# A change to a kernel

A Trainium2 kernel in Tile. Each change is traced through the code before it is run; then its result is given, and at the end why.

## The inputs

From the reference program:

~~~python
D_MODEL = 2048
BATCH = 1
SEQ = 512
DEPTH = 1
GRID_W = 64
CTX_LEN = 256
RWKV_WIDTH = 1024
RWKV_HEAD = 64
RWKV_HEADS = RWKV_WIDTH // RWKV_HEAD
LORA = 64
GN_EPS = 64e-5
ATT_WIDTH = D_MODEL - RWKV_WIDTH
HEAD_DIM = 64
N_HEADS = ATT_WIDTH // HEAD_DIM
KV_HEADS = 4
GROUP = N_HEADS // KV_HEADS
KV_WIDTH = KV_HEADS * HEAD_DIM
WINDOW = 128
BLOCK = 128
ROPE_THETA = 10000.0
NORM_EPS = 1e-6
SHIFT_COLS = 3 * RWKV_WIDTH + 4 * LORA
IN_COLS = SHIFT_COLS + RWKV_WIDTH + ATT_WIDTH + 2 * KV_WIDTH + ATT_WIDTH
kernel_name = "hymba_rwkv7_swa_prefix_dit_block"
_first_inputs = setup_inputs
_narrow_inputs = setup_inputs
~~~

The reference program's inputs, by name, type and shape:

~~~text
x: float32 [1, 512, 2048]
c: float32 [1, 2048]
ctx: float32 [1, 256, 2048]
c_ctx: float32 [2048]
w_ada: float32 [1, 2048, 6144]
b_ada: float32 [1, 6144]
norm_g: float32 [1, 2048]
w_in: float32 [1, 2048, 6912]
mu_shift: float32 [1, 3328]
w0: float32 [1, 2, 1024]
w2: float32 [1, 2, 64, 1024]
a0: float32 [1, 2, 1024]
a2: float32 [1, 2, 64, 1024]
k_k: float32 [1, 1024]
k_a: float32 [1, 1024]
r_k: float32 [1, 16, 64]
ln_x_g: float32 [1, 1024]
ln_x_b: float32 [1, 1024]
q_norm_g: float32 [1, 64]
k_norm_g: float32 [1, 64]
sink: float32 [1, 16]
w_out: float32 [1, 2048, 2048]
~~~

## The kernel

This version passes the check below. Parts that the changes do not touch are left out, as marked.

~~~python
import math
from itertools import chain, islice
from contextlib import ExitStack
import numpy as np
import concourse.bass as bass
import concourse.tile as tile
from concourse import mybir
from concourse._compat import with_exitstack
F32 = mybir.dt.float32
F32R = mybir.dt.float32r
I32 = mybir.dt.int32
BF16 = mybir.dt.bfloat16
AF = mybir.ActivationFunctionType
ALU = mybir.AluOpType
AX = mybir.AxisListType
PSUM = bass.MemoryType.PSUM
DRAM = bass.MemoryType.DRAM
D = 2048
L = 512
C = 256
T = L + C
# ... lines 22 to 28 stand in the diff
    t, lw = [], []
    for d in range(2):
        lw.append(("lwa", d, np.concatenate([lw0 + 64 * d + np.arange(64), la0 + 64 * d + np.arange(64)])))
    for p in range(8):
        t.append(("k", p, k0 + 128 * p + ar))
# ... lines 34 to 44 left out
    for p in range(8):
        t.append(("za", p, za0 + 128 * p + ar))
    return t
COLS = col_tiles()
NT = len(COLS)
# ... lines 50 to 55 stand in the diff
    c["ident"] = np.eye(128, dtype=f)
    bo = np.zeros((128, 128), f)
    bo[:64, :64] = 1
    bo[64:, 64:] = 1
    c["bones"] = bo
# ... lines 61 to 66 left out
            m[64 * h:64 * h + 64, d, 1] = (s <= t) if d == 0 else (s >= t)
    c["mar"] = m.reshape(128, 256)
# ... lines 69 to 88 stand in the diff
    rot = np.zeros((128, 128), f)
    for h in range(8):
# ... lines 91 to 96 left out
    rows = np.repeat(np.arange(L // 64), 64).astype(f)
    cols = np.tile(np.arange(64), L // 64).astype(f)
    inv = f(10000.0) ** (-np.arange(16, dtype=f) / f(16))
    ar, ac = rows[:, None] * inv, cols[:, None] * inv
    ang = np.concatenate([ar, ar, ac, ac], -1)
    c["cos"] = np.tile(np.cos(ang).T, (2, 1)).astype(f)
    c["sin"] = np.tile(np.sin(ang).T, (2, 1)).astype(f)
    i = np.arange(128)[:, None]
    j = np.arange(128)[None, :]
# ... lines 106 to 112 stand in the diff
    g = {k: np.asarray(v) for k, v in i.items()}
    o = {}
    x = np.concatenate([g["x"][0], g["ctx"][0]], 0)
    o["xh"] = x.reshape(6, 128, KC, 128).transpose(2, 1, 0, 3).reshape(KC, 128, T)
    o["cc"] = np.stack([g["c"][0], g["c_ctx"]], -1).reshape(KC, 128, 2).transpose(1, 0, 2)
# ... lines 118 to 129 left out
    par.append(np.tile(g["q_norm_g"][0], 2)[:, None])
    par.append(np.tile(g["k_norm_g"][0], 2)[:, None])
    par.append(np.broadcast_to(g["sink"][0], (128, 16)))
    o["par"] = np.concatenate(par, 1)
    wz = np.stack([g["w2"][0], g["a2"][0]], 1).reshape(2, 2, 64, 8, 128)
    o["wz"] = wz.transpose(3, 2, 0, 1, 4).reshape(8, 64, 512)
    o["wo"] = g["w_out"][0].reshape(KC, 128, KC, 128).transpose(2, 1, 0, 3)
    c = constants()
# ... lines 138 to 143 stand in the diff
for _n, _w in (("mu", 26), ("bsc", 16), ("bsh", 16), ("bga", 16), ("g", 16), ("k_k", 8), ("k_a", 8), ("r_k", 8), ("ln_g", 8),
               ("ln_b", 8), ("a0", 16), ("w0", 16), ("qg", 1), ("kg", 1), ("sink", 16)):
# ... lines 146 to 148 left out
class Body:
# ... lines 150 to 152 left out
    def pool(self, name, stack=None, **kw):
        kw.setdefault("bufs", 1)
        kw.setdefault("reuse_waits", "tile")
        return (stack or self.ctx).enter_context(self.tc.tile_pool(name=name, **kw))
    def t(self, pool, shape, tag, dt=F32, nm=None, **kw):
        self.n += 1
        return pool.tile(list(shape), dt, tag=tag, name=f"{nm or tag}_{self.n}", **kw)
    def run(self):
        nc = self.nc
        self.const_pool = self.pool("const", side="left")
        self.dram = self.pool("scr", space=DRAM, reuse_waits="pool")
# ... lines 164 to 166 left out
    def setup(self):
        nc, a = self.nc, self.a
        cp = self.const_pool
        self.kon = {}
        w = a["kon"].shape[1]
        kon = self.t(cp, (128, w), "kon")
# ... lines 173 to 178 left out
        self.ident = self.kon["ident"]
# ... lines 180 to 189 left out
        v.tensor_scalar(self.b1, self.par["bsc"], 1.0, None, ALU.add)
        v.tensor_scalar(self.h1, self.par["k_a"], 0.5, None, ALU.mult)
        v.tensor_scalar(self.h2, self.par["k_a"], -0.5, 1.0, ALU.mult, ALU.add)
        v.tensor_scalar(self.ha0, self.par["a0"], 0.5, None, ALU.mult)
# ... lines 194 to 201 stand in the diff
        self.dak = [self.t(d, (128, T), f"dak{p}") for p in range(2)]
        self.dav = [self.t(d, (128, T), f"dav{p}") for p in range(2)]
        self.dmix = [self.t(d, (128, L), f"dmix{p}") for p in range(16)]
        self.dlw = [self.t(d, (128, T), f"dlw{p}") for p in range(2)]
        self.dqf = [self.t(d, (128, L), f"dqf{p}") for p in range(8)]
# ... lines 207 to 213 left out
        for _ in range(3):
# ... lines 215 to 219 left out
    def split(self, src, pool, n):
        nc = self.nc
        hi = self.t(pool, (128, n), "whi", F32R, bufs=self.nw)
        lo = self.t(pool, (128, n), "wlo", F32R, bufs=self.nw)
# ... lines 224 to 226 left out
    def phase_a(self):
# ... lines 228 to 231 left out
        keep = self.pool("keep", es, side="left")
        self.ctx_es = ExitStack()
        xctx = self.pool("xctx", self.ctx_es, side="right")
        self.xh, self.xl, self.ch, self.cl = [], [], [], []
        self.xlat, self.xctx = xlat, xctx
        for kc in range(KC):
            self.xh.append(self.t(xlat, (128, L), f"xh{kc}", F32R))
            self.ch.append(self.t(xctx, (128, C), f"ch{kc}", F32R))
        self.lws = [[(self.t(keep, (128, L), f"lwl{d}{i}", F32R), self.t(xctx, (128, C), f"lwc{d}{i}", F32R))
                     for i in range(2)] for d in range(2)]
        es2 = ExitStack()
# ... lines 243 to 248 stand in the diff
        e1 = ExitStack()
# ... lines 250 to 260 stand in the diff
        self.ctx_es.close()
        es2.close()
        self.stage, self.nsh = self.pool("stage2", es, side="left"), 1
        e1 = ExitStack()
# ... lines 265 to 276 stand in the diff
        nc, a = self.nc, self.a
# ... lines 278 to 281 left out
        wk = self.pool("atw", e1, side="right")
        pq = self.pool("psT", e1, space=PSUM)
        self.npt = 2
        part = [self.t(mp, (128, L), f"pa{j}") for j in range(KC)]
        mh, ml, pending = [], [], []
        def halves(x):
            hi, lo = self.t(mp, (128, L), "mh", F32R, bufs=12), self.t(mp, (128, L), "ml", F32R, bufs=12)
            nc.vector.tensor_copy(hi, x)
            nc.any.tensor_tensor(lo, x, hi.bitcast(F32), ALU.subtract)
# ... lines 291 to 299 stand in the diff
            elif h < 3:
                nc.vector.tensor_tensor(part[j], acc, part[j], ALU.add)
            else:
                t = self.t(self.fk, (128, L), "ot", bufs=2)
                nc.vector.tensor_tensor(t, acc, part[j], ALU.add)
                o = self.t(self.fk, (128, L), "oo", bufs=2)
                nc.scalar.activation(o, t, AF.Identity, scale=self.gcol[:, j:j + 1])
                pending.append((j, o))
        def finish():
            j, o = pending.pop(0)
            xt = self.t(self.fk, (128, L), "xr", bufs=2)
            nc.scalar.dma_start(out=xt, in_=a["xh"][j][:, 0:L])
            pt = self.t(pq, (128, 512), "pt", bufs=2)
# ... lines 313 to 321 left out
        self.halves, self.mh = halves, mh
        self.fill = self.gemm(range(KC), range(4), a["wo"], lambda j: self.t(pa, (128, 512), "acc", bufs=2), mms, end,
                              apart=True)
        self.nfilled = 0
        self.attend(wk, pq)
        e1.close()
# ... lines 328 to 337 stand in the diff
        e1.close()
        es.close()
    def lockstep(self):
# ... lines 341 to 346 left out
        sc = self.t(lp, (128, KC, 32), "sc")
# ... lines 348 to 355 left out
        ident = self.ident
# ... lines 357 to 359 left out
        for kc in range(KC):
# ... lines 361 to 372 left out
        ada, s2, xt, wts = {}, {}, {}, {}
        for n, w in (("ada", 256), ("pt", 512)):
            self.t(pp, (128, w), n)
        accl = [self.t(pp, (128, 512), f"accl{j}") for j in range(NLOCK)]
        accc = [self.t(pp, (128, 512), f"accc{j}") for j in range(NLOCK // 2)]
        accc = [accc[j // 2][:, 256 * (j % 2):256 * (j % 2) + 256] for j in range(NLOCK)]
# ... lines 379 to 411 left out
        def turn(kc, i):
            if kc >= KC:
                return
            y, t0, nt = xk[kc][i]
            yv = y.rearrange("p (t c) -> p t c", t=nt)
            nc.vector.tensor_tensor(yv, yv, rstd[:, t0:t0 + nt].unsqueeze(2).to_broadcast([128, nt, 128]), ALU.mult)
            pt = self.t(pp, (128, 512), "pt")[:, :128 * nt]
            for t in range(nt):
                nc.tensor.transpose(pt[:, 128 * t:128 * t + 128], y[:, 128 * t:128 * t + 128], ident)
            xt = self.t(lp, (128, L), "xt", bufs=3)[:, :128 * nt]
            nc.scalar.activation(xt, pt, AF.Identity, scale=s2[kc][:, i:i + 1], bias=s2[kc][:, 2 + i:3 + i])
            hi, lo, pool, tag = ((self.xh, self.xl, self.xlat, "xl"), (self.ch, self.cl, self.xctx, "cl"))[i]
# ... lines 424 to 426 left out
        for kc in range(2):
            for pc in range(4):
                ada_part(kc, pc)
# ... lines 430 to 432 left out
            turn(0, i)
# ... lines 434 to 441 stand in the diff
                    ada_part(kc + 2, 2 * j + 1)
                elif j == 2:
                    mods(kc + 2)
            weights(kc + 2)
        for j in range(NLOCK):
            self.evac(j, accl[j], accc[j])
        es.close()
    def mms(self, pl, pc, hi, lo, kc, cstart=None):
# ... lines 450 to 464 stand in the diff
        raw, parts = [], []
# ... lines 466 to 477 left out
        for i, (j, h) in enumerate(groups):
            load(i + self.nwf - 1)
            part(i + 1)
            if apart or h == hs[0]:
                acc = begin(j)
# ... lines 483 to 493 stand in the diff
                    self.t(ps, (128, 256), "pc") if j < NCTX else None)
        def end(j, acc, h):
            self.evac(j, *acc)
            self.done.add(COLS[j][:2])
        return self.gemm(js, range(4), self.a["wt"], begin,
                         lambda acc, hi, lo, kc, first, last: self.mms(*acc, hi, lo, kc), end)
    def run_fill(self, n):
        for _ in range(n):
            next(self.fill, None)
    def evac(self, j, pl, pc):
        nc = self.nc
        kind, i, _ = COLS[j]
# ... lines 506 to 520 left out
        if kind == "lwa":
            nc.scalar.activation(o[0:64, :], o[0:64, :], AF.Tanh)
            nc.sync.dma_start(out=self.dlw[i], in_=o)
            for m in range(2):
# ... lines 525 to 527 left out
                for st, sl in zip(self.lws[i][m], (slice(0, L), slice(L, T))):
                    nc.scalar.copy(st, w[:, sl])
                    nc.vector.tensor_tensor(st[64:128], w[64:128, sl], st[64:128].bitcast(F32), ALU.subtract)
            return
        dst = {"k": self.dk, "v": self.dv, "ak": self.dak, "av": self.dav, "q": self.dq, "r": self.dr,
# ... lines 533 to 550 stand in the diff
        ntt = n // 128
        gen = lambda nm: self.t(wk, (128, 512), "g", bufs=self.ngen, nm=nm)
# ... lines 553 to 567 stand in the diff
            nc.sync.dma_start(out=w[64 * h:64 * h + 64], in_=self.a["wz"][p])
        s.whi = self.t(wk, (128, 512), "wzh", F32R)
        s.wlo = self.t(wk, (128, 512), "wzl", F32R)
        nc.scalar.copy(s.whi, w)
        nc.gpsimd.tensor_tensor(s.wlo, w, s.whi.bitcast(F32), ALU.subtract)
# ... lines 573 to 577 left out
        for t in range(ntt):
            nc.tensor.matmul(pn[:, 2 * t:2 * t + 2], lhsT=sq[:, 128 * t:128 * t + 128], rhs=self.sel2, start=True,
                             stop=True)
        ssq = self.t(wk, (128, 8), "ssq")[:, :2 * ntt]
        nc.vector.tensor_scalar(ssq, pn[:, 0:2 * ntt], 1e-24, None, ALU.max)
        yield
# ... lines 584 to 593 stand in the diff
        nc.vector.scalar_tensor_tensor(s.kk, s.k, kkp, pk[:, :n], ALU.mult, ALU.mult)
        yield
    def pipeline(self, units, wk, ps, nfill):
        n = len(units)
        pr = None
        st = {}
        nar = self.nar
        left = nfill
        for i in range(n + 2):
            if i < n:
                p, seg = units[i]
                need = {("r", p)} if seg else {("k", p), ("v", p)}
                while not need <= self.done:
                    self.run_fill(1)
                    left -= 1
            m = left // (n + 2 - i)
            left -= m
            def scan():
                u = st.pop(i - 2)
                yield from self.scan(u, wk, ps)
                if u.seg == 2:
                    yield from self.rwkv_out(u.p, u.pr, wk, ps)
            def prep():
                nonlocal pr
                p, seg = units[i]
                if seg < 2:
                    pr = type("Pair", (), {})()
# ... lines 621 to 626 stand in the diff
            parts = [("solve", key, chain(self.solve(st[i - 1], wk, ps), self.levels(st[i - 1], wk, ps))
                      if 0 < i <= n else no())]
            if nar > 2:
                parts += [("scan", key, a), ("prep", key, b)]
                if i == n:
                    while ("q", 7) not in self.done:
                        self.run_fill(1)
# ... lines 634 to 642 stand in the diff
        n = max(nfill, 1)
# ... lines 644 to 650 stand in the diff
                        break
                    self.cnt2[nm, key] = self.cnt2.get((nm, key), 0) + 1
            if f <= nfill:
                self.run_fill(1)
        for nm, key, g in parts:
# ... lines 656 to 659 left out
    def prep(self, s, p, pr, seg, wk, ps):
        nc = self.nc
        s.p, s.pr, s.seg = p, pr, seg
        lat = seg > 0
        nf = 2 if lat else 1
        n = 256
        s.t0 = {0: (0, 0), 1: (0, 256), 2: (256, 0)}[seg]
        tmp = lambda tag, shape=(128, n), **kw: self.t(wk, shape, tag, **kw)
# ... lines 668 to 675 stand in the diff
            th = []
            for m, bias in ((0, self.hw0), (1, self.ha0)):
                pz = pt("pz")[:, :n]
                i = 128 * (2 * d + m)
                nc.tensor.matmul(pz, lhsT=pr.whi[:, i:i + 128], rhs=self.lws[d][m][1 - lat][:, o], start=True, stop=False)
# ... lines 681 to 687 left out
            nc.vector.tensor_tensor_scan(sg, self.kon["rm"], sg, 0.0, ALU.mult, ALU.add)
# ... lines 689 to 704 left out
            if seg == 2:
                nc.gpsimd.tensor_tensor(pr.kds[:, o], pr.kds[:, o], kd, ALU.add)
            nc.vector.scalar_tensor_tensor(a, a, 1.0, kk, ALU.add, ALU.mult)
            nc.vector.scalar_tensor_tensor(bk[:, d, :, d, :], ch(a), -0.5, ip, ALU.mult, ALU.mult)
            nc.vector.tensor_tensor(kr[:, d, :, 0, :], ch(kk), pex, ALU.mult)
# ... lines 710 to 715 stand in the diff
        for c0 in range(0, 4, cpb):
            for e in range(2):
                pa = pt("pa")
                pav = pa.rearrange("p (c d f t) -> p c d f t", c=cpb, d=2, f=nf)
                for c in range(c0, c0 + cpb):
                    for d in range(2):
                        nc.tensor.matmul(pav[:, c - c0, d], lhsT=bk[H[e], d, c], rhs=kr[H[e], d, c], start=True,
                                         stop=True)
                m = mar if lat else mar[:, :, 0:1, :]
                nc.vector.tensor_tensor(s.ar[:, e, c0:c0 + cpb].rearrange("p c d f t -> p c (d f) t"),
                                        pav.rearrange("p c d f t -> p c (d f) t"),
# ... lines 727 to 733 stand in the diff
            for d in range(2):
                for c in range(4):
                    o = 64 * (4 * d + c)
                    nc.tensor.transpose(pk[:, o:o + 64], bk[H[e], d, c], self.ident[H[e], H[e]])
            nc.scalar.copy(s.kb[:, :, e], pk.rearrange("p (d c t) -> p d c t", d=2, c=4))
# ... lines 739 to 843 stand in the diff
            for d in range(2):
                nc.tensor.matmul(pq[H[d], m], lhsT=self.z64[H[d], m], rhs=self.r64[H[d], m], start=True, stop=True,
                                 tile_position=(64 * d, 64 * d))
        nc.scalar.copy(q_.rearrange("p e c t -> p (e c) t"), pq)
        yield
    def scan(self, s, wk, ps):
        nc = self.nc
        p, pr, seg = s.p, s.pr, s.seg
# ... lines 852 to 858 stand in the diff
        if lat:
# ... lines 860 to 871 stand in the diff
                    nc.tensor.matmul(pu[H[d], 64 * e:64 * e + 64], lhsT=s.ar[H[1 - d], e, cs[d], d, 0, :],
# ... lines 873 to 890 stand in the diff
            for e in range(2):
                for d in range(2):
                    es = slice(64 * e, 64 * e + 64)
                    nc.tensor.matmul(pw[H[d], es], lhsT=s.q[H[d], e, cs[d], :], rhs=ur[H[d], es], start=True,
                                     stop=True, tile_position=(64 * d, 64 * d))
# ... lines 896 to 899 left out
            if not (seg == 2 and last):
                pd = pu_("pd").rearrange("p (d v) -> p d v", d=2)
                for d in range(2):
                    for e in range(2):
                        nc.tensor.matmul(pd[H[e], d], lhsT=s.kb[:, d, e, cs[d], :], rhs=s.uv[:, cs[d], d, e, :],
                                         start=True, stop=True, tile_position=(0, 64 * e))
            if lat:
                for d in range(2):
                    c = cs[d] + s.t0[d] // 64
                    nc.tensor.matmul(pyv[H[c % 2], c // 2], lhsT=s.kr[:, d, cs[d], 1, :], rhs=mb[:, d], start=False,
                                     stop=False, skip_group_check=True, tile_position=(0, 64 * (c % 2)))
                for e in range(2):
                    for d in range(2):
                        c = cs[d] + s.t0[d] // 64
                        nc.tensor.matmul(pyv[H[c % 2], c // 2, 64 * e:64 * e + 64], lhsT=s.ar[:, e, cs[d], d, 1, :],
                                         rhs=s.uv[:, cs[d], d, e, :], start=False,
                                         stop=seg == 2 and last and e == 1 and d == 1, skip_group_check=True,
# ... lines 917 to 932 stand in the diff
                    nc.sync.dma_start(out=self.dmf[p], in_=s2)
            st = s2
            yield
    def rwkv_out(self, p, s, wk, ps):
        nc = self.nc
        gen = lambda nm: self.t(wk, (128, 512), "g", bufs=self.ngen, nm=nm)
        g = lambda x: x.rearrange("p (g v) -> p g v", g=8)
        bc = lambda x: x.unsqueeze(2).to_broadcast([128, 8, 64])
        py = s.py
# ... lines 942 to 955 left out
        for _ in range(4):
            yield
        pt = self.t(ps, (128, 512), "pu", bufs=self.npu, nm="pyt")
# ... lines 959 to 961 left out
        nc.scalar.activation(o, pt, AF.Identity, scale=self.par["ln_g"][:, p:p + 1], bias=self.par["ln_b"][:, p:p + 1])
# ... lines 963 to 974 left out
        ntt = n // 128
# ... lines 976 to 1049 left out
        self.vt = self.t(wk, (128, 6, 4, 64), "vt")
        self.khi, self.klo = [None] * 4, [None] * 4
    def keys(self, j, wk, ps):
        nc = self.nc
        for e in range(2):
# ... lines 1055 to 1057 left out
            hi = self.t(wk, (128, T), f"khi{j}{e}", F32R)
            lo = self.t(wk, (128, T), f"klo{j}{e}", F32R)
# ... lines 1060 to 1066 left out
        for t0, nt in ((0, 4), (4, 2)):
            pv = self.t(ps, (128, 512), "pt", bufs=self.npt)
# ... lines 1069 to 1074 left out
    def queries(self, hp, wk, ps):
# ... lines 1076 to 1082 left out
        qs = self.t(wk, (128, 2, L), "aqs", F32R, bufs=2)
        nc.scalar.copy(qs, q2)
        nc.gpsimd.tensor_tensor(qs[64:128], q2[64:128], qs[64:128].bitcast(F32), ALU.subtract)
        self.qs[hp] = qs
# ... lines 1087 to 1100 stand in the diff
        for hp, b in self.attention(wk, ps):
            if hp is not None:
                for _ in q:
                    pass
# ... lines 1105 to 1114 left out
    def attention(self, wk, ps):
        nc = self.nc
        todo = None
        for hp in range(8):
# ... lines 1119 to 1127 left out
            for b in range(4):
# ... lines 1129 to 1132 left out
                sp = self.t(ps, (128, 1280), "psc")
# ... lines 1134 to 1168 left out
        pt = self.t(wk, (128, 1280), "apt", bufs=2).rearrange("p (m q) -> p m q", q=128)
# ... lines 1170 to 1193 left out
        on = self.t(wk, (128, 4, 2, 64), "ao")
# ... lines 1195 to 1212 left out
        for sc in scs:
# ... lines 1214 to 1253 left out
~~~

## The check

Each version is built for the chip and then run in the instruction-level simulator with its race detector on. The run must end, and the outputs must be finite and agree with the reference within bounds. A version can fail by a data race, a semaphore race, a deadlock, NaN or inf, wrong values, a read of memory that it has not written, or a refusal by the build. The simulator fills memory that was never written with NaN and refuses most reads of bytes that still belong to an earlier tile. Tile gives a tile its slot at its first write; tiles of one tag take their slots in the order in which the code first writes them, while other ready work may be reordered; a deadlock over slots is found when the kernel is built. The race detector takes semaphore waits and drains, with what follows from them, as order. Queue order serves between TensorE's matmuls and transposes, except in the row-tile case below; on another engine it does not order a compute instruction's write after an earlier compute instruction's read, whatever the distance. It also counts as data races, when nothing orders them, two engines on one PSUM bank and 32-partition quadrant, reads included; two matmuls from different row tiles of one tiling mode into one bank and quadrant; and two Pool instructions in which different Q7 cores both read or both write the same 16 partitions, the cores being counted from each operand's start partition. A wait on an engine's compute instruction covers its earlier compute instructions. Most reads of SBUF or PSUM bytes last written under another tensor's name are refused, padding included.

## Change 1, to the kernel above

~~~diff
--- before.py
+++ after.py
@@ -22,7 +22,7 @@
 KC = D // 128
 KAPPA = math.exp(-0.5)
 NEG = -1.0e30
-SPEED = {"gate": 1.0, "norm": 1.0, "solve": 1.3, "prep": 1.3, "scan": 1.0, "both": 1.05}
+SPEED = ({"solve": 1, "prep": 1, "both": 1, "gate": 1}, {"solve": 1.6, "prep": 1.6, "scan": 1, "norm": 1})
 def col_tiles():
     r0, k0, v0, lw0, la0, z0, q0, ak0, av0, za0 = 0, 1024, 2048, 3072, 3200, 3328, 4352, 5376, 5632, 5888
     ar = np.arange(128)
@@ -50,6 +50,7 @@
 NCTX = 22
 NLOCK = 4
 MU_KINDS = ("lwa", "k", "v", "r")
+BLOCKS = ((0, 0), (1, 0), (0, 1), (1, 1))
 def constants():
     f = np.float32
     c = {}
@@ -69,20 +70,15 @@
     rm = np.ones((128, 256), f)
     rm[:, ::64] = 0
     c["rm"] = rm
-    i16 = np.zeros((128, 32), f)
-    i64 = np.zeros((128, 160), f)
-    for p in range(128):
-        first = p < 64
-        if (p % 32 < 16) == first:
-            i16[p, p % 32] = 1
-        a = (p % 64 < 32) == first
-        if a:
-            i64[p, p % 64] = 1
-            i64[p, 128 + p % 32] = 1
-        else:
-            i64[p, 64 + p % 64] = 1
-    c["i16"], c["i64"] = i16, i64
     return c
+def unit_rows():
+    f = np.float32
+    x0 = np.zeros((4, 4, 8, 8, 32), f)
+    for j in range(4):
+        for g in range(4):
+            for k in range(8):
+                x0[j, g, :, k, 4 * k + g] = 1
+    return x0.reshape(128, 8, 32)
 def attention_constants():
     f = np.float32
     c = {}
@@ -106,7 +102,7 @@
     c["mprev"] = np.where(j >= i, 0, NEG).astype(f)
     c["mnext"] = np.where(j <= i, 0, NEG).astype(f)
     return c
-CONST_NAMES = ("ident", "bones", "mar", "rm", "i16", "i64")
+CONST_NAMES = ("ident", "bones", "mar", "rm")
 ATT_NAMES = ("rot", "cos", "sin", "mprev", "mnext")
 def layout(i):
     f = np.float32
@@ -138,6 +134,7 @@
     o["kon"] = np.concatenate([c[n] for n in CONST_NAMES], 1)
     c = attention_constants()
     o["kat"] = np.concatenate([c[n] for n in ATT_NAMES], 1)
+    o["x0"] = unit_rows()
     return {k: np.ascontiguousarray(v) for k, v in o.items()}
 PAR = {}
 _o = 0
@@ -194,8 +191,6 @@
         v.tensor_scalar(self.hw0, self.par["w0"], 0.5, None, ALU.mult)
         self.qg = self.t(cp, (128, 1), "qg8")
         v.tensor_scalar(self.qg, self.par["qg"], 0.125, None, ALU.mult)
-        self.i32 = self.t(cp, (128, 32), "i32")
-        v.tensor_reduce(self.i32, self.ident.rearrange("p (b r) -> p r b", b=4), AX.X, ALU.add)
         d = self.dram
         self.dk = [self.t(d, (128, T), f"dk{p}") for p in range(8)]
         self.dv = [self.t(d, (128, T), f"dv{p}") for p in range(8)]
@@ -243,6 +238,8 @@
         self.stage, self.nsh = self.pool("stage", es2, side="left"), 2
         self.lockstep()
         self.done = {("k", 0), ("v", 0)}
+        self.zero = self.t(keep, (1, 128), "zero", BF16)
+        nc.gpsimd.memset(self.zero, 0.0)
         self.dmf = [self.t(self.dram, (128, 2, 64), f"dmf{p}") for p in range(8)]
         self.sel2 = self.kon["bones"].rearrange("p (h c) -> p h c", h=2)[:, :, 0]
         self.nunit, self.cnt, self.cnt2 = 0, {}, {}
@@ -250,11 +247,11 @@
         ps = self.pool("psA", e1, space=PSUM)
         wk = self.pool("cwk", self.ctx_es, side="right")
         pq = self.pool("psB", e1, space=PSUM)
-        self.npt, self.npu, self.nper, self.nar, self.ngen, self.ntm = 2, 1, 2, 2, 1, 1
-        self.qmats(wk, self.nper)
+        self.npt, self.npu, self.nar, self.ngen, self.ntm = 2, 1, 2, 1, 1
+        self.qmats(wk)
         self.fill = self.project(range(NLOCK, NCTX), ps)
         self.gate_steps = self.gate_cols(wk, pq)
-        self.pipeline([(p, 0) for p in range(8)], wk, pq, (NCTX - NLOCK) * 16)
+        self.pipeline([(p, 0) for p in range(8)], wk, pq, (NCTX - NLOCK) * 48)
         for _ in self.gate_steps:
             pass
         e1.close()
@@ -265,12 +262,12 @@
         wk = self.pool("lwk", e1, side="right")
         ps = self.pool("psA2", e1, space=PSUM)
         pq = self.pool("psB2", e1, space=PSUM)
-        self.npt, self.npu, self.nper, self.nar, self.ngen, self.ntm = 2, 2, 2, 3, 2, 1
-        self.qmats(wk, self.nper)
+        self.npt, self.npu, self.nar, self.ngen, self.ntm = 2, 2, 3, 2, 1
+        self.qmats(wk)
         self.fill = self.project(range(NCTX, NT), ps)
         units = [(p, seg) for p in range(8) for seg in (1, 2)]
-        self.run_fill(16)
-        self.pipeline(units, wk, pq, (NT - NCTX - 1) * 16)
+        self.run_fill(48)
+        self.pipeline(units, wk, pq, (NT - NCTX - 1) * 48)
         e1.close()
         es.close()
     def phase_b(self):
@@ -291,9 +288,9 @@
             mh.append(hi)
             ml.append(lo)
         def mms(acc, hi, lo, kc, first, last):
-            nc.tensor.matmul(acc, lhsT=hi, rhs=mh[kc], start=first, stop=False)
-            nc.tensor.matmul(acc, lhsT=hi, rhs=ml[kc], start=False, stop=False)
-            nc.tensor.matmul(acc, lhsT=lo, rhs=mh[kc], start=False, stop=last)
+            for n, (w, m) in enumerate(((hi, mh), (hi, ml), (lo, mh))):
+                nc.tensor.matmul(acc, lhsT=w, rhs=m[kc], start=first and n == 0, stop=last and n == 2)
+                yield
         def end(j, acc, h):
             if h == 0:
                 nc.scalar.copy(part[j], acc)
@@ -328,10 +325,10 @@
         e1 = ExitStack()
         self.fk = self.pool("fin", e1, side="right")
         pq = self.pool("psO", e1, space=PSUM)
-        while self.nfilled < 16 * KC:
+        while self.nfilled < 48 * KC:
             self.run_fill(1)
             self.nfilled += 1
-            if pending and self.nfilled % 4 == 2:
+            if pending and self.nfilled % 12 == 6:
                 finish()
         while pending:
             finish()
@@ -434,8 +431,9 @@
         for kc in range(KC):
             whi, wlo = wts.pop(kc)
             for j in range(NLOCK):
-                self.mms(accl[j], accc[j], whi[:, 128 * j:128 * j + 128], wlo[:, 128 * j:128 * j + 128], kc,
-                         cstart=(kc == 0 and j % 2 == 0))
+                for _ in self.mms(accl[j], accc[j], whi[:, 128 * j:128 * j + 128], wlo[:, 128 * j:128 * j + 128], kc,
+                                  cstart=(kc == 0 and j % 2 == 0)):
+                    pass
                 if j < 2:
                     turn(kc + 1, j)
                     ada_part(kc + 2, 2 * j)
@@ -450,15 +448,12 @@
         nc = self.nc
         st, sp = kc == 0, kc == KC - 1
         cst = st if cstart is None else cstart
-        nc.tensor.matmul(pl, lhsT=hi, rhs=self.xh[kc], start=st, stop=False)
-        if pc is not None:
-            nc.tensor.matmul(pc, lhsT=hi, rhs=self.ch[kc], start=cst, stop=False, skip_group_check=True)
-        nc.tensor.matmul(pl, lhsT=hi, rhs=self.xl[kc], start=False, stop=False)
-        if pc is not None:
-            nc.tensor.matmul(pc, lhsT=hi, rhs=self.cl[kc], start=False, stop=False, skip_group_check=True)
-        nc.tensor.matmul(pl, lhsT=lo, rhs=self.xh[kc], start=False, stop=sp)
-        if pc is not None:
-            nc.tensor.matmul(pc, lhsT=lo, rhs=self.ch[kc], start=False, stop=sp, skip_group_check=True)
+        for n, (w, x, c) in enumerate(((hi, self.xh, self.ch), (hi, self.xl, self.cl), (lo, self.xh, self.ch))):
+            nc.tensor.matmul(pl, lhsT=w, rhs=x[kc], start=st and n == 0, stop=sp and n == 2)
+            if pc is not None:
+                nc.tensor.matmul(pc, lhsT=w, rhs=c[kc], start=cst and n == 0, stop=sp and n == 2,
+                                 skip_group_check=True)
+            yield
     def gemm(self, tiles, hs, w, begin, mms, end, apart=False):
         nc = self.nc
         groups = [(j, h) for h in hs for j in tiles] if apart else [(j, h) for j in tiles for h in hs]
@@ -483,11 +478,13 @@
             hi, lo = parts.pop(0)
             for k in range(4):
                 last = (apart or h == hs[-1]) and k == 3
-                mms(acc, hi[:, 128 * k:128 * k + 128], lo[:, 128 * k:128 * k + 128], 4 * h + k,
-                    (apart or h == hs[0]) and k == 0, last)
-                if last:
-                    end(j, acc, h)
-                yield
+                n = 0
+                for _ in mms(acc, hi[:, 128 * k:128 * k + 128], lo[:, 128 * k:128 * k + 128], 4 * h + k,
+                             (apart or h == hs[0]) and k == 0, last):
+                    n += 1
+                    if last and n == 3:
+                        end(j, acc, h)
+                    yield
     def project(self, js, ps):
         def begin(j):
             return (self.t(ps, (128, 512), "pl", bufs=2),
@@ -533,18 +530,17 @@
                "zr": self.dzr, "za": self.dza}[kind][i]
         n = T if pc is not None else L
         nc.scalar.dma_start(out=dst, in_=o[:, :n])
-    def qmats(self, pool, n):
-        nc = self.nc
-        self.lev = []
-        for i in range(n):
-            h, r = self.t(pool, (128, 8, 32), f"lh{i}"), self.t(pool, (128, 8, 32), f"lr{i}")
-            nc.gpsimd.memset(h, 0.0)
-            nc.gpsimd.tensor_copy(r, self.kon["i16"].unsqueeze(1).to_broadcast([128, 8, 32]))
-            self.lev.append((h, r))
+    def qmats(self, pool):
+        nc = self.nc
         self.r64, self.z64 = self.t(pool, (128, 8, 64), "r64"), self.t(pool, (128, 8, 64), "z64")
-        i64 = self.kon["i64"]
-        for x, d0, d1 in ((self.r64, i64[:, 0:64], i64[:, 0:64]), (self.z64, i64[:, 64:128], i64[:, 64:128])):
-            nc.gpsimd.tensor_copy(x, d0.unsqueeze(1).to_broadcast([128, 8, 64]))
+        for x, rows in ((self.r64, (0, 3)), (self.z64, (1, 2))):
+            nc.gpsimd.memset(x, 0.0)
+            for i in rows:
+                r = slice(32 * i, 32 * i + 32)
+                nc.gpsimd.tensor_copy(x[r, :, 32 * (i % 2):32 * (i % 2) + 32],
+                                      self.ident[r, r].unsqueeze(1).to_broadcast([32, 8, 32]))
+        self.nraw = self.t(pool, (128, 31, 32), "nraw")
+        nc.gpsimd.memset(self.nraw, 0.0)
     def pair(self, s, p, wk, ps, lat):
         nc = self.nc
         n, off = (L, 0) if lat else (C, L)
@@ -553,15 +549,16 @@
         s.lat, s.n, s.off = lat, n, off
         s.k = self.t(wk, (128, n), "k")
         nc.sync.dma_start(out=s.k, in_=self.dk[p][:, off:off + n])
-        s.v = self.t(wk, (128, n + 64), "v")
-        nc.gpsimd.memset(s.v[:, 0:64], 0.0)
-        nc.sync.dma_start(out=s.v[:, 64:64 + n], in_=self.dv[p][:, off:off + n])
+        s.v = self.t(wk, (128, n), "v")
+        nc.sync.dma_start(out=s.v, in_=self.dv[p][:, off:off + n])
+        self.n += 1
+        s.vt = self.t(self.dram, (n, 128), f"vt{self.n}")
         if lat:
             s.r = self.t(wk, (128, n), "r")
             nc.sync.dma_start(out=s.r, in_=self.dr[p])
             s.kds = self.t(wk, (128, n), "kds")
             s.py = None
-            s.mf = self.t(wk, (128, 2, 64), "mf", bufs=2)
+            s.mf = self.t(wk, (128, 2, 64), "mf")
             nc.sync.dma_start(out=s.mf, in_=self.dmf[p])
         w = gen("wz")
         for h in range(2):
@@ -584,10 +581,17 @@
         inv = self.rsqrt(wk, ssq, 2 * ntt)
         for _ in range(4):
             yield
+        pv = self.t(ps, (128, 512), "pt", bufs=self.npt, nm="pv")[:, :n]
+        for t in range(ntt):
+            nc.tensor.transpose(pv[:, 128 * t:128 * t + 128], s.v[:, 128 * t:128 * t + 128], self.ident)
+        vt = gen("vt")[:, :n]
+        nc.scalar.copy(vt, pv)
+        nc.sync.dma_start(out=s.vt.rearrange("(t q) c -> q t c", q=128), in_=vt.rearrange("q (t c) -> q t c", c=128))
+        yield
         s.kk = self.t(wk, (128, n), "kk")
         pk = self.t(ps, (128, 512), "pt", bufs=self.npt, nm="pinv")
         for t in range(ntt):
-            ix = self.t(wk, (128, 128), "invx", bufs=2)
+            ix = self.t(wk, (128, 128), "invx")
             nc.scalar.copy(ix.rearrange("p (h c) -> p h c", h=2),
                                   inv[:, 2 * t:2 * t + 2].unsqueeze(2).to_broadcast([128, 2, 64]))
             nc.tensor.transpose(pk[:, 128 * t:128 * t + 128], ix, self.ident)
@@ -621,6 +625,13 @@
                     yield from self.pair(pr, p, wk, ps, seg > 0)
                 st[i] = type("Unit", (), {})()
                 yield from self.prep(st[i], p, pr, seg, wk, ps)
+                if nar > 2:
+                    yield from self.stacks(st[i], wk, ps)
+            def late():
+                yield from a
+                yield from b
+                if i < n:
+                    yield from self.stacks(st[i], wk, ps)
             key = (units[0][1] > 0, i % 2)
             no = lambda: iter(())
             a, b = scan() if i >= 2 else no(), prep() if i < n else no()
@@ -634,9 +645,9 @@
                         m -= 1
                     norms = self.norms(wk, ps)
                 if i >= n:
-                    parts.append(("norm", key, islice(norms, 20) if i == n else norms))
+                    parts.append(("norm", key, islice(norms, 26) if i == n else norms))
             else:
-                parts += [("both", key, chain(a, b)), ("gate", key, islice(self.gate_steps, 7))]
+                parts += [("prep", key, b), ("both", key, late()), ("gate", key, islice(self.gate_steps, 7))]
             self.weave(parts, m)
     def weave(self, parts, nfill):
         count = {}
@@ -644,7 +655,7 @@
         for f in range(1, n + 1):
             for nm, key, g in parts:
                 total = self.cnt.get((nm, key), 24)
-                while count.get(nm, 0) * n < f * total * SPEED[nm]:
+                while count.get(nm, 0) * n < f * total * SPEED[key[0]][nm]:
                     count[nm] = count.get(nm, 0) + 1
                     if next(g, self) is self:
                         count[nm] = 10 ** 9
@@ -668,8 +679,8 @@
         pt = lambda nm: self.t(ps, (128, 512), "pt", bufs=self.npt, nm=nm)
         ch = lambda x: x.rearrange("p (c t) -> p c t", t=64)
         H = (slice(0, 64), slice(64, 128))
-        kr = s.kr = tmp("kr", (128, 2, 4, nf, 64), bufs=self.nar)
-        bk = tmp("bk", (128, 2, 4, 2, 64))
+        kr = s.kr = tmp("kr", (128, 2, 4, nf, 64), bufs=3)
+        bk = s.bk = tmp("bk", (128, 2, 4, 2, 64))
         s.pc = tmp("pc", (128, 2, 4), bufs=4)
         for d in range(2):
             o = slice(s.t0[d], s.t0[d] + n)
@@ -710,6 +721,14 @@
             if lat:
                 nc.gpsimd.tensor_tensor(kr[:, d, :, 1, :], ch(pr.r[:, o]), pin, ALU.mult)
             yield
+    def stacks(self, s, wk, ps):
+        nc = self.nc
+        p, pr, seg, kr, bk = s.p, s.pr, s.seg, s.kr, s.bk
+        lat = seg > 0
+        nf = 2 if lat else 1
+        tmp = lambda tag, shape, **kw: self.t(wk, shape, tag, **kw)
+        pt = lambda nm: self.t(ps, (128, 512), "pt", bufs=self.npt, nm=nm)
+        H = (slice(0, 64), slice(64, 128))
         s.ar = tmp("ar", (128, 2, 4, 2, nf, 64), bufs=self.nar)
         cpb = 512 // (2 * nf * 64)
         mar = self.kon["mar"].rearrange("p (d f t) -> p d f t", d=2, f=2)
@@ -727,7 +746,7 @@
                                         m.rearrange("p d f t -> p (d f) t").unsqueeze(1).to_broadcast(
                                             [128, cpb, 2 * nf, 64]), ALU.mult)
                 yield
-        self.relay_out(s)
+        self.relay_out(s, wk)
         s.kb = tmp("kb", (128, 2, 2, 4, 64), bufs=self.nar)
         for e in range(2):
             pk = pt("pkb")
@@ -739,105 +758,80 @@
             yield
         s.uv = tmp("uv", (128, 4, 2, 2, 64), bufs=self.nar)
         for d in range(2):
-            pv = pt("pv")
-            for c in range(4):
-                t = s.t0[d] + 64 * c
-                if d == 0:
-                    nc.tensor.transpose(pv[:, 128 * c:128 * c + 128], pr.v[:, t:t + 128], self.ident)
-                else:
-                    nc.tensor.transpose(pv[H[0], 128 * c:128 * c + 128], pr.v[:, t + 64:t + 128], self.ident)
-            nc.scalar.copy(s.uv[H[1 - d], :, d], pv[H[1 - d]].rearrange("p (c e t) -> p c e t", c=4, e=2))
-            yield
+            nc.sync.dma_start(out=s.uv[H[1 - d], :, d].rearrange("q c e v -> q c (e v)"),
+                              in_=pr.vt[s.t0[d]:s.t0[d] + 256].rearrange("(c q) w -> q c w", q=64))
+        yield
         if seg == 2:
             rr = self.t(wk, (128, 512), "g", bufs=self.ngen, nm="rr")
             nc.vector.scalar_tensor_tensor(rr, pr.r, self.par["r_k"][:, p:p + 1], pr.kds, ALU.mult, ALU.mult)
             pb_ = pt("pbon")
             nc.tensor.matmul(pb_, lhsT=self.kon["bones"], rhs=rr, start=True, stop=True)
             pr.bv = self.t(wk, (128, 512), "bv", bufs=2)
-            nc.vector.tensor_tensor(pr.bv, pb_, pr.v[:, 64:64 + L], ALU.mult)
+            nc.vector.tensor_tensor(pr.bv, pb_, pr.v, ALU.mult)
             yield
-    def relay_out(self, s):
+    def relay_out(self, s, wk):
         nc = self.nc
         self.n += 1
-        s.it, s.iy = (self.t(self.dram, (2, 2, 2, 8, 16, 16), f"{x}{self.n}") for x in ("it", "iy"))
-        for d in range(2):
-            for q in range(2):
-                for h in range(2):
-                    o = 32 * q + 16 * h
-                    src = s.ar[64 * d + o:64 * d + o + 16, :, :, d, 0, o:o + 16].rearrange("s e c t -> s (e c) t")
-                    nc.sync.dma_start(out=s.it[d, h, q].rearrange("m s t -> s m t"), in_=src)
+        s.it = self.t(self.dram, (4, 8, 32, 32), f"it{self.n}")
+        s.iw = self.t(self.dram, (4, 8, 4, 8, 32), f"iw{self.n}")
+        s.x = self.t(wk, (128, 8, 32), "xi", bufs=2)
+        nt = self.t(wk, (128, 256), "th0", bufs=self.ntm, nm="nt").rearrange("p (m t) -> p m t", m=8)
+        nc.sync.dma_start(out=s.x, in_=self.a["x0"])
+        for j, (d, q) in enumerate(BLOCKS):
+            r, o = slice(64 * d + 32 * q, 64 * d + 32 * q + 32), 32 * q
+            src = s.ar[r, :, :, d, 0, o:o + 32].rearrange("s e c t -> s (e c) t")
+            if d:
+                nc.vector.transpose(nt[r], src)
+                src = nt[r]
+            nc.sync.dma_start(out=s.it[j].rearrange("m s t -> s m t"), in_=src)
+        for j in range(4):
+            nc.sync.dma_start(out=self.nraw[32 * j:32 * j + 8], in_=s.it[j][:, 0:31])
     def solve(self, s, wk, ps):
         nc, v = self.nc, self.nc.vector
-        flat = lambda y: y.rearrange("d h q m s t -> (d h q m) s t")
-        s.lh, s.lr = self.lev[self.nunit % len(self.lev)]
-        self.nunit += 1
-        ab = self.t(wk, (64, 16, 16), "xu")
-        ai = self.t(wk, (64, 16, 16), "ai")
-        nc.sync.dma_start(out=ai[0:32], in_=flat(s.it)[0:32])
-        nc.sync.dma_start(out=ab[32:64], in_=flat(s.it)[32:64])
-        v.tensor_copy(ai[32:64], ab[32:64].rearrange("p a b -> p b a"))
-        x = self.t(wk, (64, 16, 16), "xi")
-        tm = self.t(wk, (64, 64), "xtmp")
-        nc.gpsimd.memset(x, 0.0)
-        nc.gpsimd.memset(x.rearrange("p a b -> p (a b)")[:, 0::17], 1.0)
-        yield
-        for i in range(15):
-            m, w = 15 - i, i + 1
-            tv = tm[:, :m * w].rearrange("p (a b) -> p a b", a=m)
-            v.tensor_tensor(tv, ai[:, i, i + 1:16].unsqueeze(2).to_broadcast([64, m, w]),
-                            x[:, i, 0:w].unsqueeze(1).to_broadcast([64, m, w]), ALU.mult)
-            v.tensor_tensor(x[:, i + 1:16, 0:w], x[:, i + 1:16, 0:w], tv, ALU.add)
-            yield
-        xt = self.t(wk, (64, 16, 16), "xu")
-        v.tensor_copy(xt, x.rearrange("p a b -> p b a"))
-        for d in range(2):
-            for h in range(2):
-                o = 32 * d + 16 * h
-                nc.sync.dma_start(out=flat(s.iy)[o:o + 16], in_=(x, xt)[h][o:o + 16])
-        for d in range(2):
-            for q in range(2):
-                for h in range(2):
-                    o = 64 * d + 32 * q + 16 * h
-                    nc.sync.dma_start(out=(s.lh if h == d else s.lr)[o:o + 16, :, 16 * h:16 * h + 16],
-                                      in_=s.iy[d, h, q].rearrange("m s t -> s m t"))
+        nb, x = self.t(wk, (128, 31, 32), "nb"), s.x
+        flat = lambda y: y.rearrange("p s t -> p (s t)")
+        v.stream_shuffle(flat(nb), flat(self.nraw), [p % 8 for p in range(32)])
+        yield
+        tm = self.t(wk, (128, 80), "xtmp")
+        for i in range(31):
+            m, w = i // 4 + 1, 31 - i
+            if m < 2:
+                for k in range(m):
+                    v.scalar_tensor_tensor(x[:, k, i + 1:], nb[:, i, i + 1:], x[:, k, i:i + 1], x[:, k, i + 1:],
+                                           ALU.mult, ALU.add)
+            else:
+                tv = tm[:, :m * w].rearrange("p (a b) -> p a b", a=m)
+                v.tensor_tensor(tv, x[:, 0:m, i].unsqueeze(2).to_broadcast([128, m, w]),
+                                nb[:, i, i + 1:].unsqueeze(1).to_broadcast([128, m, w]), ALU.mult)
+                v.tensor_tensor(x[:, 0:m, i + 1:], x[:, 0:m, i + 1:], tv, ALU.add)
+            if i % 4 == 3:
+                yield
+        for j in range(4):
+            nc.sync.dma_start(out=s.iw[j].rearrange("k g m b -> (g m) k b"), in_=x[32 * j:32 * j + 32])
+        qt = self.t(wk, (128, 8, 32), "qt")
+        for j, (d, q) in enumerate(BLOCKS):
+            r = slice(64 * d + 32 * q, 64 * d + 32 * q + 32)
+            o = (self.z64 if d == q else self.r64)[r, :, 32 * q:32 * q + 32]
+            nc.sync.dma_start(out=o if q else qt[r], in_=s.iw[j].rearrange("k g m b -> (k g) m b"))
+            if q == 0:
+                nc.vector.transpose(o, qt[r])
         yield
     def levels(self, s, wk, ps):
         nc = self.nc
-        R = [slice(32 * i, 32 * i + 32) for i in range(4)]
         H = (slice(0, 64), slice(64, 128))
         bank = lambda nm, w: self.t(ps, (128, 512), "lv", nm=nm)[:, :8 * w].rearrange(
             "p (m t) -> p m t", m=8)
-        z = self.t(wk, (128, 8, 32), "zz")
-        qd = self.t(wk, (128, 8, 32), "qd")
         q_ = s.q = self.t(wk, (128, 2, 4, 64), "qq", bufs=2)
         pz = bank("plz", 32)
-        for m in range(8):
-            e, c = m // 4, m % 4
-            for i in range(4):
-                nc.tensor.matmul(pz[R[i], m], lhsT=s.ar[R[i], e, c, i // 2, 0, R[i % 2]], rhs=s.lh[R[i], m],
-                                 start=True, stop=True, tile_position=(32 * i, 32 * i))
-        nc.vector.tensor_tensor(z, pz, self.i32.unsqueeze(1).to_broadcast([128, 8, 32]), ALU.add)
-        yield
-        pq = bank("plq", 32)
-        for m in range(8):
-            for i in range(4):
-                l, r = (s.lr, z) if i in (0, 3) else (z, s.lr)
-                nc.tensor.matmul(pq[R[i], m], lhsT=l[R[i], m], rhs=r[R[i], m], start=True, stop=True,
-                                 tile_position=(32 * i, 32 * i))
-        nc.vector.tensor_copy(qd, pq)
-        nc.scalar.copy(self.r64[R[1], :, 32:64], pq[R[1]])
-        nc.scalar.copy(self.r64[R[2], :, 0:32], pq[R[2]])
-        yield
-        pz = bank("plz", 32)
+        A, B = [slice(96 * d, 96 * d + 32) for d in range(2)], [slice(32 + 32 * d, 64 + 32 * d) for d in range(2)]
+        C = [slice(32 * d, 32 * d + 32) for d in range(2)]
         for m in range(8):
             e, c = m // 4, m % 4
             for d in range(2):
-                k = R[3 * d]
-                nc.tensor.matmul(pz[H[d], m], lhsT=s.ar[k, e, c, d, 0, :], rhs=qd[k, m], start=True, stop=True,
-                                 tile_position=(96 * d, 64 * d))
+                nc.tensor.matmul(pz[B[d], m], lhsT=s.ar[A[d], e, c, d, 0, C[1 - d]], rhs=self.z64[A[d], m, C[d]],
+                                 start=True, stop=True, tile_position=(96 * d, 32 + 32 * d))
         for d in range(2):
-            nc.vector.tensor_tensor(self.z64[H[d], :, R[d]], pz[H[d]],
-                                    self.kon["i64"][H[d], 128:160].unsqueeze(1).to_broadcast([64, 8, 32]), ALU.add)
+            nc.scalar.copy(self.z64[B[d], :, C[d]], pz[B[d]])
         yield
         pq = bank("plq", 64)
         for m in range(8):
@@ -852,7 +846,7 @@
         lat = seg > 0
         if seg == 1:
             pr.py = self.t(ps, (128, 512), "py", bufs=1)
-            z = pr.v[0:1, 0:64].bitcast(BF16)
+            z = self.zero
             for t in range(4):
                 nc.tensor.matmul(pr.py[:, 128 * t:128 * t + 128], lhsT=z, rhs=z, start=t == 0, stop=False,
                                  skip_group_check=True)
@@ -860,12 +854,18 @@
             pyv = pr.py.rearrange("p (t w) -> p t w", t=4)
         H = (slice(0, 64), slice(64, 128))
         pu_ = lambda nm: self.t(ps, (128, 512), "pu", bufs=self.npu, nm=nm)[:, :128]
-        bm = self.sel2.unsqueeze(2).to_broadcast([128, 2, 64])
+        sc = self.t(wk, (128, 4, 2), "sc4")
+        nc.gpsimd.memset(sc[:, 0:1, 0:1], 1.0)
+        nc.gpsimd.tensor_copy(sc[:, 1:4, 0], s.pc[:, 0, 0:3])
+        nc.gpsimd.tensor_copy(sc[:, :, 1], s.pc[:, 1, ::-1])
+        ms = self.t(wk, (128, 4, 2, 2), "ms4")
+        nc.gpsimd.tensor_tensor(ms.rearrange("p i d e -> p (i d) e"),
+                                sc.rearrange("p i d -> p (i d)").unsqueeze(2).to_broadcast([128, 8, 2]),
+                                self.sel2.unsqueeze(1).to_broadcast([128, 8, 2]), ALU.mult)
         st = pr.mid if seg == 2 else pr.mf if lat else None
         for i in range(4):
             cs = (i, 3 - i)
             last = i == 3
-            sc = (None if i == 0 else s.pc[:, 0, i - 1:i], s.pc[:, 1, cs[1]:cs[1] + 1])
             pu = pu_("pu")
             for e in range(2):
                 for d in range(2):
@@ -873,18 +873,20 @@
                                      rhs=s.uv[H[1 - d], cs[d], d, e, :], start=e == 0, stop=st is None and e == 1,
                                      skip_group_check=True, tile_position=(64 * (1 - d), 64 * d))
             mb = None
+            if last and seg == 1:
+                s2 = pr.mid = self.t(wk, (128, 2, 64), "smid")
+            elif not last or seg == 0:
+                s2 = self.t(wk, (128, 2, 64), "sm", bufs=2)
             if st is not None:
                 mb = self.t(wk, (128, 2, 2, 64), "mb", bufs=2)
-                for d in range(2):
-                    src = st[:, d].unsqueeze(1).to_broadcast([128, 2, 64])
-                    if sc[d] is None:
-                        nc.vector.tensor_tensor(mb[:, d], src, bm, ALU.mult)
-                    else:
-                        nc.vector.scalar_tensor_tensor(mb[:, d], src, sc[d], bm, ALU.mult, ALU.mult)
+                nc.vector.tensor_tensor(mb, st.unsqueeze(2).to_broadcast([128, 2, 2, 64]),
+                                        ms[:, i].unsqueeze(3).to_broadcast([128, 2, 2, 64]), ALU.mult)
+                if not (seg == 2 and last):
+                    nc.gpsimd.tensor_tensor(s2, st, sc[:, i].unsqueeze(2).to_broadcast([128, 2, 64]), ALU.mult)
                 for d in range(2):
                     nc.tensor.matmul(pu[H[d]], lhsT=s.kr[:, d, cs[d], 0, :], rhs=mb[:, d], start=False, stop=True,
                                      skip_group_check=True, tile_position=(0, 64 * d))
-            ur = self.t(wk, (128, 128), "ur", bufs=2)
+            ur = self.t(wk, (128, 128), "ur")
             nc.vector.tensor_copy(ur, pu)
             yield
             pw = pu_("pw")
@@ -917,16 +919,10 @@
                                          tile_position=(0, 64 * (c % 2)))
                 if seg == 2 and last:
                     break
-            if last and seg == 1:
-                s2 = pr.mid = self.t(wk, (128, 2, 64), "smid")
-            else:
-                s2 = self.t(wk, (128, 2, 64), "sm", bufs=2)
             if st is None:
                 nc.vector.tensor_copy(s2, pd)
             else:
-                for d in range(2):
-                    nc.vector.scalar_tensor_tensor(s2[:, d], st[:, d], 1.0 if sc[d] is None else sc[d], pd[:, d],
-                                                   ALU.mult, ALU.add)
+                nc.vector.tensor_tensor(s2, s2, pd, ALU.add)
             if last:
                 nc.vector.tensor_scalar(s2[:, 0], s2[:, 0], s.pc[:, 0, 3:4], None, ALU.mult)
                 if not lat:
@@ -1087,14 +1083,14 @@
         yield
     def attend(self, wk, ps):
         self.qs = {}
-        quarter = 4 * KC
+        quarter = 12 * KC
         def fill_to(n):
             while self.nfilled < min(n, quarter * (len(self.mh) // 4)):
                 self.run_fill(1)
                 self.nfilled += 1
         self.attention_setup(wk)
         for _ in chain(self.keys(0, wk, ps), self.queries(0, wk, ps)):
-            fill_to(self.nfilled + 1)
+            fill_to(self.nfilled + 3)
         q = iter(())
         more = self.keys(1, wk, ps)
         n0, c, half, steps = self.nfilled, 0, 88, 160
~~~

### Trace

1. Hunks in order.
- `SPEED` becomes a pair indexed by `key[0]`; `BLOCKS` is added.
- `i16`, `i64`, `i32` go; `unit_rows` gives input `x0` (128, 8, 32).
- `self.zero` (1, 128) BF16 replaces the zero columns of `s.v`.
- `mms` becomes a generator; fill counts are multiplied by 3.
- `qmats` builds `r64`, `z64` by memset and copies, plus `nraw` (128, 31, 32).
- `pair` transposes `v` into DRAM `s.vt`; `mf`, `invx`, `ur` drop to one slot.
- `pipeline` adds `late()`; in the context phase `b` is in both "prep" and "both".
- `prep` is split, `stacks` is new; `kr` gets `bufs=3`.
- `relay_out`, `solve`, `levels` invert 32x32 blocks through `s.it`, `nraw`, `nb`, `s.x`, `s.iw`, `qt`.
- `scan` adds `sc`, `ms`, and a GpSimd write of `s2`.

2. Do the fill counts agree? A tile has 4 h × 4 k × 3 yields = 48. The output gemm has 16 × 4 × 4 × 3 = 768 = `48 * KC`, and a quarter is 192 = `12 * KC`. `end` runs at `n == 3`, after the matmul with `stop`. The start flags sit on `n == 0` only. All consistent.

3. Are the `SPEED` keys complete? Context parts are solve, prep, both, gate; latent parts are solve, scan, prep, norm. Both dictionaries hold them. Sharing `b` is legal for a generator: `yield from b` finishes what "prep" left, and `stacks` follows `a`.

4. Is `qmats` sound? Each copy starts at partition 32i, with source `self.ident[r, r]` on the same partitions. The preceding memset and the copies use the same cores for the same partitions, and Tile orders the overlapping writes. `z64` rows 1, 2 get identities at columns 32:64 and 0:32; `r64` rows 0, 3 at 0:32 and 32:64. `solve` fills `z64` for (0,0), (1,1) and `r64` for (0,1), (1,0), which are the other row blocks. Every byte is written by the memset first.

5. Is `nraw` complete before the shuffle? `nc.gpsimd.memset(self.nraw, 0.0)` covers all 128 partitions; the DMAs fill partitions 32j..32j+7 from `s.it[j][:, 0:31]`, shape (8, 31, 32). All four `s.it[j]` are written in the loop above. `nt[r]` is read only for d = 1, right after `nc.vector.transpose(nt[r], src)`. `nraw` has one buffer: `solve(i-1)` is first in `parts` and its first step is the shuffle, so it is traced before `relay_out(i)` overwrites it.

6. Does `tm` hold the products? m·w = (i//4+1)(31−i): i=4 gives 54, i=12 gives 76, i=16 gives 75, i=20 gives 66, i=30 gives 8. The maximum 76 fits in 80. Row 4k+g needs k ≤ i//4, so `0:m` covers every live row. `x0` places the one at column 4k+g on partition (j, g, m), and the two `s.iw` views `(g m) k b` and `(k g) m b` give row 4k+g. `qt[r]` is written for q = 0 before its transpose.

7. Do the new `levels` matmuls collide? For d=0 the operands are at partitions 0:32 and the output at 32:64; for d=1 operands 96:128, output 64:96. These are different row tiles on one bank but different quadrants, and `tile_position` matches both starts. `nc.scalar.copy(self.z64[B[d], :, C[d]], pz[B[d]])` reads only written partitions.

8. Is `s.vt` written before it is read? `pair` writes all n rows; `stacks` reads `pr.vt[s.t0[d]:s.t0[d] + 256]`, rows 0:256 in the context phase (n = 256) and up to 512 in the latent one. `pair` runs earlier in the same chain, or for seg 2 in the previous unit's `prep`, so the read follows the write.

9. Who writes `sc` in `scan`? It is a fresh tile, `sc = self.t(wk, (128, 4, 2), "sc4")`, with elements [i, d]. The writers:
- `nc.gpsimd.memset(sc[:, 0:1, 0:1], 1.0)` writes [0, 0].
- `nc.gpsimd.tensor_copy(sc[:, 1:4, 0], s.pc[:, 0, 0:3])` writes [1,0], [2,0], [3,0].
- `nc.gpsimd.tensor_copy(sc[:, :, 1], s.pc[:, 1, ::-1])` writes [0..3, 1].
That is 1 + 3 + 4 = 8 of 8 elements, so `ms` reads a fully written tile. The values match the old tuple: 1, pc[0, i−1], and pc[1, 3−i]. `s.pc[:, 0, 3]` was read before as well; the writer of `s.pc` is left out.

10. Is `s2` written before `nc.vector.tensor_tensor(s2, s2, pd, ALU.add)`? Seg 0, i=0: `st` is None, so `tensor_copy(s2, pd)` writes it. Seg 0, i=1..3, and seg 1: the GpSimd product writes all of `s2`. Seg 2, i=3: no tile is made and the loop breaks. With two "sm" slots, `s2` and `st` are live together and the older one has no reader left. In seg 1, `st` is taken before `pr.mid` is set at i=3. `mb[p, d, e, v] = st[p, d, v] · ms[p, i, d, e]` equals the old product.

11. Do the slot counts close in the context phase? `kr`: prep(i) may now be traced before scan(i−2) ends, so units i−2, i−1, i are live, which `bufs=3` holds. `ar`, `kb`, `uv` keep `self.nar` = 2, and `stacks(i)` follows scan(i−2) inside `late()`. `bk` has one slot, read only by `stacks(i−1)` of the previous weave. `pc` has four. "xi" has two: x(i) is written while x(i−1) is solved.

12. Does the single `mf` slot deadlock? `mf(p)` is read in scan of unit 2p at step 2p+2, iteration 0. `pair(p+1)` also runs at step 2p+2 and loads `mf(p+1)` with `nc.sync.dma_start` in its first step. The order of parts is solve, scan, prep. With m about 82 fills a weave and totals near 10 to 24, each part takes its first step at f=1 (0 < total). Scan's first step runs up to the first `yield`, past `mb` and the GpSimd product that read `st = pr.mf`. So the readers are traced before the new load, and none depends on a later sync DMA. The wait closes.

13. Does `nt` on tag "th0" block? It is allocated after `prep(i)` has finished tracing and read by DMAs in `relay_out` at once. Most of the earlier "th0" readers lie in left-out lines of `prep`. `vt` on tag "g" is copied and stored within one step; its neighbours on that tag in `rwkv_out` are left out.

14. Space and legality. Added per partition: `nraw` and `nb` 3968 B each, "xi" 2048, `qt` 1024, one more context `kr` 2048. Removed: `lh`/`lr` 4096, `xu`, `ai`, `xi`, `zz`, `qd` 5120, `ur`, `mf`, `invx` 1536, `v` 256. Growth is about 2 KiB and the total cannot be formed. No GpSimd operand lies in PSUM: `st`, `sc`, `s2` are SBUF. The zero matmul is K=1 bf16, (1,128) against (1,128), written by the memset.

15. Weighing. No printed line shows an unwritten read, a quadrant conflict or a slot cycle. The riskiest new access is the one-slot `mf` load, closed by `parts += [("scan", key, a), ("prep", key, b)]`; next is the shuffle of `nraw`, closed by its memset. The orientation of the inverted blocks depends on left-out masks, and the space margin is unseen. The forecast is a pass.

Verdict before the run: it passes the check (chance of passing: 66 in 100).

### Result

The version passed the check.

## Why change 1 passed

A near version failed with a data race:

~~~text
PsumBankConflict: PSUM bank conflict (core 0): PE WRITE(pu_689_2970) and the earlier PE WRITE(pu_689_2970) both use PSUM bank 7, partitions 0-31, and nothing orders them: the earlier instruction is PE instruction #1346 and engine PE is only synchronized with PE instructions through #1331. PSUM collision: two Tensor Engine matmuls from different row tiles (stationary operands at SBUF partitions 64 and 0, tiling mode 64x64) write the same PSUM bank quadrant (partitions 0-63 and 0-63) without ordering. The PE array runs different row tiles of one tiling mode concurrently; on trn2 this is NRT error 1004 (PSUM_COLLISION) at 4 or more fp32 columns per matmul and silently wrong sums at 1-2 columns. [cut]
~~~

From that version to this one (the hunks that bear on the fault; 2 others are left out):

~~~diff
--- before.py
+++ after.py
@@ -859,4 +859,8 @@
         nc.gpsimd.tensor_copy(sc[:, 1:4, 0], s.pc[:, 0, 0:3])
         nc.gpsimd.tensor_copy(sc[:, :, 1], s.pc[:, 1, ::-1])
+        ms = self.t(wk, (128, 4, 2, 2), "ms4")
+        nc.gpsimd.tensor_tensor(ms.rearrange("p i d e -> p (i d) e"),
+                                sc.rearrange("p i d -> p (i d)").unsqueeze(2).to_broadcast([128, 8, 2]),
+                                self.sel2.unsqueeze(1).to_broadcast([128, 8, 2]), ALU.mult)
         st = pr.mid if seg == 2 else pr.mf if lat else None
         for i in range(4):
@@ -869,12 +873,18 @@
                                      rhs=s.uv[H[1 - d], cs[d], d, e, :], start=e == 0, stop=st is None and e == 1,
                                      skip_group_check=True, tile_position=(64 * (1 - d), 64 * d))
+            mb = None
+            if last and seg == 1:
+                s2 = pr.mid = self.t(wk, (128, 2, 64), "smid")
+            elif not last or seg == 0:
+                s2 = self.t(wk, (128, 2, 64), "sm", bufs=2)
             if st is not None:
-                sd = self.t(wk, (128, 2, 64), "sd", bufs=2)
-                nc.vector.tensor_tensor(sd, st, sc[:, i].unsqueeze(2).to_broadcast([128, 2, 64]), ALU.mult)
-                for e in range(2):
-                    for d in range(2):
-                        nc.tensor.matmul(pu[H[d], 64 * e:64 * e + 64], lhsT=s.kr[H[e], d, cs[d], 0, :],
-                                         rhs=sd[H[e], d], start=False, stop=e == 1, skip_group_check=True,
-                                         tile_position=(64 * e, 64 * d))
+                mb = self.t(wk, (128, 2, 2, 64), "mb", bufs=2)
+                nc.vector.tensor_tensor(mb, st.unsqueeze(2).to_broadcast([128, 2, 2, 64]),
+                                        ms[:, i].unsqueeze(3).to_broadcast([128, 2, 2, 64]), ALU.mult)
+                if not (seg == 2 and last):
+                    nc.gpsimd.tensor_tensor(s2, st, sc[:, i].unsqueeze(2).to_broadcast([128, 2, 64]), ALU.mult)
+                for d in range(2):
+                    nc.tensor.matmul(pu[H[d]], lhsT=s.kr[:, d, cs[d], 0, :], rhs=mb[:, d], start=False, stop=True,
+                                     skip_group_check=True, tile_position=(0, 64 * d))
             ur = self.t(wk, (128, 128), "ur")
             nc.vector.tensor_copy(ur, pu)
@@ -899,8 +909,6 @@
                 for d in range(2):
                     c = cs[d] + s.t0[d] // 64
-                    for e in range(2):
-                        nc.tensor.matmul(pyv[H[c % 2], c // 2, 64 * e:64 * e + 64], lhsT=s.kr[H[e], d, cs[d], 1, :],
-                                         rhs=sd[H[e], d], start=False, stop=False, skip_group_check=True,
-                                         tile_position=(64 * e, 64 * (c % 2)))
+                    nc.tensor.matmul(pyv[H[c % 2], c // 2], lhsT=s.kr[:, d, cs[d], 1, :], rhs=mb[:, d], start=False,
+                                     stop=False, skip_group_check=True, tile_position=(0, 64 * (c % 2)))
                 for e in range(2):
                     for d in range(2):
~~~

The easiest place to break was the state term in `scan`. The rule is on the Trainium skill page "PSUM — Partial Sum Buffer", and the message agrees with it: matmuls from different row tiles of one tiling mode must not write one bank and quadrant unordered.

The near version contracted each head apart, with `lhsT=s.kr[H[e], d, cs[d], 0, :]` and `tile_position=(64 * e, 64 * d)`. For one `d`, stationary partitions 0 and 64 both wrote `pu[H[d], ...]`. Its message names `pu_689_2970`, stationary partitions 64 and 0, output partitions 0-63. At least one of the pair is in that loop, because the first `pu` loop alone keeps its row tiles in separate halves; that first loop has stationary 64 for `d` = 0, so it may supply the other side.

This version keeps `lhsT=s.kr[:, d, cs[d], 0, :], rhs=mb[:, d]` with `tile_position=(0, 64 * d)`: one matmul over all 128 partitions, the heads kept apart by `self.sel2` inside `ms`. The `pyv` state matmul keeps the same form. The first `pu` loop, which stands in both versions, is safe alone: `(64 * (1 - d), 64 * d)` sends each row tile to its own partition half.

`ms` reads `sc`, whose 8 elements are all written (1 + 3 + 4). The pass is a simulator result; the chip was not run.

The trace in hindsight. The forecast was right. Steps 7, 9 and 10 decided it: disjoint quadrants in `levels`, a fully written `sc`, and `mb` equal to the old product. The trace never tested the `scan` matmuls for row-tile conflicts, where the near version failed; the change leaves those lines as they were. Step 4 is false in "use the same cores for the same partitions": the check counts cores from each operand's start partition, so a copy that starts at partition 32, 64 or 96 uses other cores than the memset of all 128; only its second reason, that Tile orders the overlapping writes, holds. Step 14's sum mixes the phases and is incomplete. Its listed items add 13,056 B in the context phase and 11,008 B in the latent one, but `mf` is made only in the latent phase, so they free 10,496 B and 11,008 B. It leaves out `sc4` and `ms4` (96 B), the longer `xtmp` (64 B), `zero` (256 B) and the removed `i16`, `i64` and `i32` (896 B). With these, the printed tiles grow by 2,080 B in the context phase and shrink by 480 B in the latent one, so "about 2 KiB" holds for the context phase alone. Steps 12 and 13 rested on left-out lines of `weave`, `prep` and `rwkv_out`. The result settles space, slots and block orientation.

To carry over. When a change reworks how a state is fed to 64-row matmuls that accumulate into one PSUM tile, list each matmul's stationary start partition and output quadrants, and check that no two row tiles of one tiling mode write the same quadrant without a wait.
